# A change to a kernel

A Trainium2 kernel in Tile. Each change is traced through the code before it is run; then its result is given, and at the end why.

## The inputs

From the reference program:

~~~python
D_MODEL = 1024
BATCH = 1
SEQ = 1024
DEPTH = 2
CTX_LEN = 256
GRID_W = 64
MIX_W = D_MODEL
FOURIER_W = MIX_W // 4
FOURIER_GROUPS = 4
FOURIER_GD = FOURIER_W // FOURIER_GROUPS
POOL_W = MIX_W // 4
POOL_WINDOWS = (2, 4, 8, 16)
POOL_GD = POOL_W // len(POOL_WINDOWS)
ATTN_W = MIX_W - FOURIER_W - POOL_W
QK_DIM = 64
V_DIM = 2 * QK_DIM
N_HEADS = ATTN_W // V_DIM
QK_W = N_HEADS * 2 * QK_DIM
Q_BLOCK = 128
ROPE_THETA = 10000.0
EPS = 1e-6
A_OFF = 0
B_OFF = A_OFF + FOURIER_W
Q_OFF = B_OFF + POOL_W
K_OFF = Q_OFF + QK_W
V_OFF = K_OFF + QK_W
G_OFF = V_OFF + ATTN_W
IN_W = G_OFF + MIX_W
kernel_name = "hybrid_fourier_pool_diffattn_dit"
_drawn_inputs = setup_inputs
def setup_inputs(seed: int = 0) -> dict:
    key = jax.random.key(seed)
    ks = jax.random.split(key, 16)
    f32 = jnp.float32
    nrm = lambda k, shape: jax.random.normal(k, shape, dtype=f32)
    return {
        'x': nrm(ks[0], (BATCH, SEQ, D_MODEL)),
        'c': nrm(ks[1], (BATCH, D_MODEL)),
        'ctx': nrm(ks[2], (BATCH, CTX_LEN, D_MODEL)),
        'c_ctx': nrm(ks[3], (D_MODEL,)),
        'norm_g': 1.0 + 0.02 * nrm(ks[4], (DEPTH, D_MODEL)),
        'w_mod': nrm(ks[5], (DEPTH, D_MODEL, 3 * D_MODEL)) * D_MODEL ** -0.5,
        'b_mod': 0.02 * nrm(ks[6], (DEPTH, 3 * D_MODEL)),
        'w_in': nrm(ks[7], (DEPTH, D_MODEL, IN_W)) * D_MODEL ** -0.5,
        'w_fourier': nrm(ks[8], (DEPTH, FOURIER_GROUPS, FOURIER_GD, FOURIER_GD)) * FOURIER_GD ** -0.5,
        'w_pool': nrm(ks[9], (DEPTH, len(POOL_WINDOWS), POOL_GD, POOL_GD)) * POOL_GD ** -0.5,
        'pool_scale': 1.0 + 0.1 * nrm(ks[10], (DEPTH, POOL_W)),
        'qk_norm_g': 1.0 + 0.02 * nrm(ks[11], (DEPTH, 2, QK_DIM)),
        'lam_vecs': 0.1 * nrm(ks[12], (DEPTH, 4, QK_DIM)),
        'subln_g': 1.0 + 0.02 * nrm(ks[13], (DEPTH, V_DIM)),
        'w_out': nrm(ks[14], (DEPTH, MIX_W, D_MODEL)) * MIX_W ** -0.5,
    }
def setup_inputs(seed=0):
    import zlib
    import numpy as np
    out = dict(_drawn_inputs(seed))
    spreads = {}
    factors = {'norm_g': 4.325, 'qk_norm_g': 8.0, 'lam_vecs': 5.691, 'subln_g': 8.0}
    for name, (base, spread) in spreads.items():
        noise = np.random.default_rng([zlib.crc32(name.encode()), seed]).standard_normal(out[name].shape)
        drawn = base * np.exp(spread * noise) if base else spread * noise
        out[name] = jnp.asarray(drawn.astype(out[name].dtype))
    for name, factor in factors.items():
        out[name] = (out[name] * factor).astype(out[name].dtype)
    return out
~~~

## The kernel

This version passes the check below. Parts that the changes do not touch are left out, as marked.

~~~python
import math
import numpy as np
import concourse.bass as bass
import concourse.bacc as bacc
import concourse.tile as tile
from concourse import mybir
from concourse.bass_utils import run_bass_kernel_spmd
F32 = mybir.dt.float32
F32R = mybir.dt.float32r
AF = mybir.ActivationFunctionType
ALU = mybir.AluOpType
AX = mybir.AxisListType
PSUM = bass.MemoryType.PSUM
DRAM = bass.MemoryType.DRAM
D = 1024
SEQ = 1024
CTX = 256
NTOK = SEQ + CTX
KT = D // 128
NH = 4
EPS = 1e-6
MULT, ADD, SUB = ALU.mult, ALU.add, ALU.subtract
GATE_F, IN_A, GATE_P, IN_B, GATE_T0, GATE_T1, IN_K0, IN_K1, IN_Q0, IN_Q1, IN_V0, IN_V1 = range(12)
CHUNK_COL = [2048, 0, 2304, 256, 2560, 2816, 1024, 1280, 512, 768, 1536, 1792]
def build(tc, I, out):
    nc = tc.nc
    pe, act, dve, pool, sp = nc.tensor, nc.scalar, nc.vector, nc.gpsimd, nc.sync
    cpool = tc.alloc_tile_pool(name="const", bufs=1)
    big = tc.alloc_tile_pool(name="big", bufs=28)
    wp = tc.alloc_tile_pool(name="w", bufs=2)
    e2p = tc.alloc_tile_pool(name="e2", bufs=9)
    smp = tc.alloc_tile_pool(name="sm", bufs=12)
    PSP = {}
    drp = tc.alloc_tile_pool(name="dr", bufs=1, space=DRAM)
    cnt = [0]
    def nm(s):
        cnt[0] += 1
        return f"{s}_{cnt[0]}"
    def T5(shape, dt=F32):
        return big.tile(shape, dt, tag="t5", name=nm("t5"))
    def E2(shape=(128, 512), dt=F32):
        return e2p.tile(list(shape), dt, tag="e2", name=nm("e2"))
    def SM(n=1, dt=F32):
        return smp.tile([128, n], dt, tag=f"sm{n}", name=nm("sm"), bufs=16 if n == 1 else 4)
    def ps_phase(which):
        if PSP:
            PSP["pool"].release()
        PSP["pool"] = tc.alloc_tile_pool(name=nm("ps"), bufs=8 if which == "A" else 2, space=PSUM, reuse_waits="tile")
    def PS(dt=F32):
        return PSP["pool"].tile([128, 1536], dt, tag="S", name=nm("S"))
    def PX(dt=F32, n=512):
        return PSP["pool"].tile([128, n], dt, tag="x", name=nm("x"))
    def C(shape, name, dt=F32):
        return cpool.tile(shape, dt, name=name)
    cT = C([128, KT, 2], "cT")
    sp.dma_start(cT, I["cT"])
    ident = C([128, 128], "ident")
# ... lines 58 to 62 left out
    identR = C([128, 128], "identR", F32R)
# ... lines 64 to 66 left out
    mhalf = C([128, 8], "mhalf")
# ... lines 68 to 70 left out
    pooledge = C([128, 2, 16], "pooledge")
    act.dma_start(pooledge, I["pooledge"])
    pscT = C([128, 2, 2], "pscT")
    act.dma_start(pscT, I["pscT"])
    sc = C([128, KT, 2], "sc")
    th = SM(16)
    act.activation(th, cT.rearrange("p k t -> p (k t)"), AF.Tanh, scale=0.5)
    dve.scalar_tensor_tensor(sc.rearrange("p k t -> p (k t)"), th, 1.0, cT.rearrange("p k t -> p (k t)"), ADD, MULT)
    dve.tensor_scalar(sc, sc, 0.5, None, MULT)
    shiftT = [C([128, KT, 2], f"shiftT{l}") for l in range(2)]
    scaleT = [C([128, KT, 2], f"scaleT{l}") for l in range(2)]
    lamneg = [C([128, 1], f"lamneg{l}") for l in range(2)]
# ... lines 83 to 88 stand in the diff
        lam_init = 0.8 - 0.6 * math.exp(-0.3 * l)
        lv = E2([128, 4, 64])
        act.dma_start(lv.rearrange("p a b -> p (a b)"), I["lam"][l:l + 1].partition_broadcast(128)[:, 0, :])
        pr = E2([128, 2, 64])
        dve.tensor_tensor(pr, lv[:, 0:4:2, :], lv[:, 1:4:2, :], MULT)
        s2 = SM(2)
        dve.tensor_reduce(s2, pr, AX.X, ADD)
        act.activation(s2, s2, AF.Exp)
        t = SM(1)
        dve.tensor_tensor(t, s2[:, 1:2], s2[:, 0:1], SUB)
        dve.tensor_scalar(lamneg[l], t, -lam_init, None, ADD)
        sg = E2([128, 128])
        act.dma_start(sg, I["subln"][l:l + 1].partition_broadcast(128)[:, 0, :])
        dve.tensor_scalar(sublnR[l], sg, 0.5 * (1.0 - lam_init), None, MULT)
    def mod_finish(l, k, sh, scl):
        n = sh.shape[1]
        def cols(t, o):
            return t[:, l, o + k:o + k + n].unsqueeze(2).to_broadcast([128, n, 2])
        dve.tensor_tensor(shiftT[l][:, k:k + n, :], sh, cols(bmodT, 0), ADD)
        t = SM(16)
        tv = t.rearrange("p (k t) -> p k t", t=2)[:, 0:n, :]
        dve.tensor_tensor(tv, scl, cols(bmodT, 8), ADD)
        dve.tensor_scalar(tv, tv, 1.0, None, ADD)
        dve.tensor_tensor(scaleT[l][:, k:k + n, :], tv, cols(ngT, 0), MULT)
# ... lines 113 to 119 stand in the diff
    def mod0_mm(k, ws):
        ps = PX()
        psv = ps[:, 0:4].rearrange("p (c t) -> p c t", t=2)
        for i in range(2):
            for kk in range(KT):
                pe.matmul(psv[:, i, :], lhsT=ws[i][:, kk, :], rhs=sc[:, kk, :], start=(kk == 0), stop=(kk == KT - 1))
        mod_finish(0, k, psv[:, 0:1, :], psv[:, 1:2, :])
    def mod_acc(src, c0, sides, res, eng2=None):
        acc = T5([128, 2, 512])
        res.append(acc)
        ws = []
# ... lines 131 to 137 left out
        for kp in range(KT // 2):
            for k in range(2 * kp, 2 * kp + 2):
                for s in sides:
                    a, w, sk = acc[:, s, :], ws[kp][:, k % 2, :], sc[:, k, s:s + 1]
                    if k == 0:
                        dve.tensor_scalar(a, w, sk, None, MULT)
                    else:
                        dve.scalar_tensor_tensor(a, w, sk, a, MULT, ADD)
            if kp + 2 < KT // 2:
                load(kp + 2)
            yield
    def gate_rows(l, src, c0, sides):
        for hf in range(2):
            accs = []
            yield from mod_acc(src, c0 + hf * 512, sides, accs)
# ... lines 153 to 158 stand in the diff
                sp.dma_start(growd[l][s][:, hf * 512:hf * 512 + 512], bm)
    def mod1():
        m1 = C([128, 2, KT, 2], "m1")
        m1v = m1.rearrange("p a k t -> p (a k) t")
# ... lines 163 to 168 stand in the diff
                for s in range(2):
                    pe.matmul(psv[:, ct, s:s + 1], lhsT=accs[0][:, s, ct * 128:ct * 128 + 128],
                              rhs=ones[:, 0:1], start=True, stop=True)
# ... lines 172 to 223 stand in the diff
        for k in range(KT):
            proj_T_k(ps, H, W, ct, ntok, k)
        return ps
    def proj_tok(H, W, npair, post):
        for p in range(npair):
            bank = PX()
            for i in range(2):
                j = 2 * p + i
                n = 0
                for k in range(KT):
                    for hi, wi in ((0, 0), (0, 1), (1, 0)):
                        pe.matmul(bank[:, i * 256:i * 256 + 256], lhsT=H[k][hi][:, j * 128:j * 128 + 128],
                                  rhs=W[wi][:, k, :], start=(n == 0), stop=(n == 3 * KT - 1))
                        n += 1
            post(p, bank)
    def fourier_tabs(l):
        tabs = [E2([128, 4, 128]) for _ in range(5)]
        for i in range(4):
            sp.dma_start(tabs[i], I["dft"][:, i])
        sp.dma_start(tabs[4], I["dftc"])
        return tabs
    def fourier_mix(l, ct):
        cs = E2([128, 4, 128])
        sp.dma_start(cs[:, 0:2, :], I["cd"])
        sp.dma_start(cs[:, 2, :], I["wfb"][l, ct])
        M = T5([128, 3, 256])
        ps = PX()
        for i in range(2):
            pe.matmul(ps[:, i * 128:i * 128 + 128], lhsT=cs[:, i, :], rhs=cs[:, 2, :], start=True, stop=True)
        act.activation(M[:, 0, 0:128], ps[:, 0:128], AF.Copy)
        act.activation(M[:, 0, 128:256], ps[:, 128:256], AF.Copy, scale=-1.0)
        act.activation(M[:, 1, 0:128], ps[:, 128:256], AF.Copy)
        act.activation(M[:, 1, 128:256], ps[:, 0:128], AF.Copy)
        pool.tensor_scalar(M[:, 2, :], M[:, 1, :], -1.0, 0.0, MULT, ADD)
        return M
    def fourier_fft(A, ntok):
        RT = math.sqrt(0.5)
        F = T5([128, 10, 128])
# ... lines 262 to 284 left out
    def fourier_mm(F, M, tabs, gs, ntok):
        zf = T5([128, NTOK])
        nh = 3 if ntok > SEQ else 2
        def part1(half):
            ks = range(half * 4, half * 4 + (4 if half < 2 else 2))
            U = T5([128, 4, 256])
            for kp in range(0, len(ks), 2):
                ps = PX()
                for i in range(2):
                    tm = TERMS[ks[kp + i]]
                    for n, (zi, mi) in enumerate(tm):
                        pe.matmul(ps[:, i * 256:i * 256 + 256], lhsT=F[:, zi, :], rhs=M[:, mi, :],
                                  start=(n == 0), stop=(n == len(tm) - 1))
                act.activation(U[:, kp:kp + 2, :].rearrange("p a b -> p (a b)"), ps, AF.Copy)
            return U
        def part2(half, U):
            py = PX()
            for i in range(4 if half < 2 else 2):
                if half < 2:
                    co, si = tabs[half][:, i, :], tabs[2 + half][:, i, :]
                else:
                    co, si = tabs[4][:, i, :], tabs[4][:, 2 + i, :]
                pe.matmul(py[:, i * 128:i * 128 + 128], lhsT=U[:, i, 0:128], rhs=co, start=True, stop=False)
                pe.matmul(py[:, i * 128:i * 128 + 128], lhsT=U[:, i, 128:256], rhs=si, start=False, stop=True)
            if half < 2:
                def v(t):
                    return t[:, 0:SEQ].rearrange("p (b a) -> p a b", a=8)[:, half * 4:half * 4 + 4, :]
                yv = py.rearrange("p (a b) -> p a b", a=4)
            else:
                def v(t):
                    return t[:, SEQ:NTOK].rearrange("p (b a) -> p a b", a=2)
                yv = py[:, 0:256].rearrange("p (a b) -> p a b", a=2)
            dve.tensor_tensor(v(zf), yv, v(gs), MULT)
        Us = [part1(0)]
        for half in range(nh):
            if half + 1 < nh:
                Us.append(part1(half + 1))
            part2(half, Us[half])
        hi = T5([128, NTOK], F32R)
        lo = T5([128, NTOK], F32R)
# ... lines 325 to 333 stand in the diff
        for c0, L in ((0, SEQ), (SEQ, CTX)):
            if c0 >= ntok:
                continue
            Lp = L + 16
            new = T5 if c0 == 0 else E2
# ... lines 339 to 341 left out
            for q0 in range(0, L, 512):
                m = min(512, L - q0)
                ps = PX()
# ... lines 345 to 355 left out
            for part, t in ((slice(0, 64), s2), (slice(64, 128), s4)):
                ed = SM(16)
                for e0, o in ((8, 0), (L, 8)):
                    dve.tensor_tensor(ed[part, o:o + 8], t[part, e0:e0 + 8], pooledge[part, ct, o:o + 8], MULT)
                    dve.tensor_tensor(ed[part, o:o + 8], ed[part, o:o + 8], u[part, e0:e0 + 8], SUB)
                dve.scalar_tensor_tensor(u[part, 8:8 + L], t[part, 8:8 + L], poolw[part, ct:ct + 1],
                                         u[part, 8:8 + L], MULT, SUB)
                for e0, o in ((8, 0), (L, 8)):
                    dve.tensor_copy(u[part, e0:e0 + 8], ed[part, o:o + 8])
            dve.tensor_tensor(u[:, 8:8 + L], u[:, 8:8 + L], gs[:, c0:c0 + L], MULT)
            zs.append((u, c0, L))
        hi = T5([128, NTOK], F32R)
        lo = T5([128, NTOK], F32R)
        for u, c0, L in zs:
# ... lines 370 to 381 stand in the diff
            for p, (c0, m) in zip(ps, cols(ntokA)):
                act.activation(t[:, c0:c0 + m], p[:, :m], AF.Tanh, scale=0.5)
                dve.scalar_tensor_tensor(g[:, c0:c0 + m], t[:, c0:c0 + m], 1.0, p[:, :m], ADD, MULT)
            return g
        def copy_post(ps):
            t = T5([128, NTOK])
            for p, (c0, m) in zip(ps, cols(ntokA)):
# ... lines 389 to 475 stand in the diff
                    for zi, wi in ((0, 0), (0, 1), (1, 0)):
                        pe.matmul(ps, lhsT=zr[k][zi][:, j * 128:j * 128 + 128], rhs=W[wi][:, k, :],
                                  start=(n == 0), stop=(n == 11))
# ... lines 479 to 493 stand in the diff
                t = E2([128, 8, 64])
# ... lines 495 to 612 stand in the diff
            for m in range(2):
                for f in range(2):
# ... lines 615 to 621 stand in the diff
            j, h = u
            s = st[u]
            k0, nk = rng(j)
            S = PS()
# ... lines 626 to 632 stand in the diff
            nb = SM(1)
            rqs = rq[:, j, 2 * h + m:2 * h + m + 1]
            dve.tensor_scalar(nb, mx, rqs, -1.0, MULT, MULT)
            s["S"] = s.get("S", []) + [(S, nb, rqs)]
        def expo(u, m):
            s = st[u]
            k0, nk = rng(u[0])
            S, nb, rqs = s["S"][m]
            p = T5([128, NTOK])
            ls = SM(1)
            act.activation(p[:, :nk], S[:, :nk], AF.Exp, bias=nb, scale=rqs, accum_out=ls)
            s["p"].append(p)
# ... lines 645 to 662 stand in the diff
            if t0 >= nkt:
                return
            if t0 == 0:
                s["PT"] = T5([128, 10, 128])
            n = min(4, nkt - t0)
            ps = PX()
            for i in range(n):
                pe.transpose(ps[:, i * 128:i * 128 + 128], s["p"][0][:, (t0 + i) * 128:(t0 + i + 1) * 128], ident)
            act.activation(s["PT"][:, t0:t0 + n, :].rearrange("p a b -> p (a b)"), ps[:, :n * 128], AF.Copy)
        def pv(u):
            j, h = u
            s = st[u]
            k0, nk = rng(j)
            kt0, nkt = k0 // 128, nk // 128
            o = PX()
            for t in range(nkt):
                pe.matmul(o[:, 0:128], lhsT=s["PT"][:, t, :], rhs=vv[h][:, kt0 + t, :], start=(t == 0), stop=(t == nkt - 1))
            osq = e2p.tile([128, 128], F32, tag="osq", name=nm("osq"), bufs=1)
# ... lines 681 to 705 stand in the diff
                for zz, wi in ((s["zh"], 0), (s["zh"], 1), (s["zl"], 0)):
                    pe.matmul(ps, lhsT=zz[:, k, :], rhs=Wa[hf][wi][:, k, :], start=(n == 0), stop=(n == 11))
# ... lines 708 to 730 stand in the diff
                p_trans(old, 4)
            if 1 in fin:
                z_trans(fin[1])
            if 2 in fin:
                out_proj(fin[2], 0)
            if 3 in fin:
                out_proj(fin[3], 1)
# ... lines 738 to 754 stand in the diff
def _tables():
    f4 = np.float32
    rows = SEQ // 64
    inv = (f4(10000.0) ** (-np.arange(0, 32, 2, dtype=f4) / f4(32))).astype(f4)
    row = np.repeat(np.arange(rows), 64).astype(f4)
# ... lines 760 to 781 left out
    for b in range(2):
        sl = slice(64 * b, 64 * b + 64)
# ... lines 784 to 789 left out
    for g, w in enumerate((2, 4, 8, 16)):
        ct, p0 = g // 2, 64 * (g % 2)
        lo, hi = w // 2, w - w // 2 - 1
# ... lines 793 to 801 left out
def _layout(x, c, ctx, c_ctx, norm_g, w_mod, b_mod, w_in, w_fourier, w_pool, pool_scale,
            qk_norm_g, lam_vecs, subln_g, w_out):
    A = lambda v: np.asarray(v)
# ... lines 805 to 808 left out
    wm = A(w_mod)
# ... lines 810 to 816 left out
    wi = A(w_in)
    cols = []
    for ch in range(12):
        cc = np.arange(CHUNK_COL[ch], CHUNK_COL[ch] + 256)
        if ch in (IN_K0, IN_K1, IN_Q0, IN_Q1):
            cc = cc.reshape(4, 64)[:, perm].reshape(256)
# ... lines 823 to 825 left out
    for key, src in (("wfb", A(w_fourier)), ("wpb", A(w_pool))):
# ... lines 827 to 839 left out
def kernel(**inputs):
    arrays = _layout(**inputs)
    nc = bacc.Bacc("TRN2", target_bir_lowering=False, num_devices=1)
    I = {k: nc.dram_tensor(f"in_{k}_dram", v.shape, mybir.dt.from_np(v.dtype), kind="ExternalInput").ap()
# ... lines 844 to 849 left out
~~~

## The check

Each version is built for the chip and then run in the instruction-level simulator with its race detector on. The run must end, and the outputs must be finite and agree with the reference within bounds. A version can fail by a data race, a semaphore race, a deadlock, NaN or inf, wrong values, a read of memory that it has not written, or a refusal by the build. The simulator fills memory that was never written with NaN and refuses most reads of bytes that still belong to an earlier tile. Tile gives a tile its slot at its first write; tiles of one tag take their slots in the order in which the code first writes them, while other ready work may be reordered; a deadlock over slots is found when the kernel is built. The race detector takes semaphore waits and drains, with what follows from them, as order. Queue order serves between TensorE's matmuls and transposes, except in the row-tile case below; on another engine it does not order a compute instruction's write after an earlier compute instruction's read, whatever the distance. It also counts as data races, when nothing orders them, two engines on one PSUM bank and 32-partition quadrant, reads included; two matmuls from different row tiles of one tiling mode into one bank and quadrant; and two Pool instructions in which different Q7 cores both read or both write the same 16 partitions, the cores being counted from each operand's start partition. A wait on an engine's compute instruction covers its earlier compute instructions. Most reads of SBUF or PSUM bytes last written under another tensor's name are refused, padding included.

## Change 1, to the kernel above

~~~diff
--- before.py
+++ after.py
@@ -83,6 +83,8 @@
     sublnR = [C([128, 128], f"subln{l}") for l in range(2)]
     xpart = [drp.tile([10, 128, D], F32, name=f"xpart{l}") for l in range(2)]
     x1 = drp.tile([10, 128, D], F32, name="x1")
+    qd = [drp.tile([10, 128, 512], F32, name=f"qd{l}") for l in range(2)]
+    r1 = C([128, 10], "r1")
     gsd = [drp.tile([10, 128, 512], F32, name=f"gsd{l}") for l in range(2)]
     growd = [[drp.tile([128, D], F32, name=f"growd{l}_{t}") for t in range(2)] for l in range(2)]
     def lam_setup(l):
@@ -113,7 +115,7 @@
     def mod0_load(k):
         ws = []
         for i in range(2):
-            w = T5([128, KT, 128]) if i else wp.tile([128, KT, 128], F32, tag="st", name=nm("wm"), bufs=2)
+            w = T5([128, KT, 128])
             sp.dma_start(w, I["wmA"][8 * i + k])
             ws.append(w)
         return ws
@@ -153,6 +155,7 @@
             for s in sides:
                 bm = E2()
                 sp.dma_start(bm, I["bmodg"][l:l + 1, hf * 512:hf * 512 + 512].partition_broadcast(128)[:, 0, :])
+                yield
                 ps = PX()
                 pe.matmul(ps, lhsT=ones, rhs=accs[0][:, s, :], start=True, stop=True)
                 dve.tensor_tensor(bm, ps, bm, ADD)
@@ -163,6 +166,7 @@
         for q in range(4):
             accs = []
             yield from mod_acc(I["wmB"], q * 512, (0, 1), accs)
+            yield
             ps = PX()
             psv = ps[:, 0:8].rearrange("p (c t) -> p c t", t=2)
             for ct in range(4):
@@ -172,52 +176,71 @@
             dve.tensor_copy(m1v[:, 4 * q:4 * q + 4, :], psv)
         mod_finish(1, 0, m1[:, 0], m1[:, 1])
         yield from gate_rows(1, I["wmB"], 2048, (0,))
-    def x_norm(src, j):
+    def x_load(src, j):
         x = T5([128, D])
         sp.dma_start(x, src[j])
+        return x
+    def x_rms(x, r):
         ss = SM(2)
         for hf in range(2):
             sq = E2()
             act.activation(sq, x[:, hf * 512:hf * 512 + 512], AF.Square, accum_out=ss[:, hf:hf + 1])
-        r = SM(1)
         pool.tensor_tensor(r, ss[:, 0:1], ss[:, 1:2], ADD)
         pool.tensor_scalar(r, r, 1.0 / D, EPS, MULT, ADD)
         pool.tensor_tensor(r, r, mhalf[:, 0:1], ALU.pow)
-        dve.tensor_scalar(x, x, r, None, MULT)
-        return x
-    GROUPS = ((2, (8, 9), 1), (0, (0, 1, 2, 3), 0), (1, (4, 5, 6, 7), 0))
-    def h_block(l, k, xn, H):
-        for g, tiles, s in GROUPS:
-            n = 128 * len(tiles)
-            c0 = tiles[0] * 128
-            ps = PX()
-            for i, j in enumerate(tiles):
-                pe.transpose(ps[:, i * 128:i * 128 + 128], xn[j][:, k * 128:k * 128 + 128], ident)
-            hf = E2()
-            dve.tensor_scalar(hf[:, :n], ps[:, :n], scaleT[l][:, k, s:s + 1], shiftT[l][:, k, s:s + 1], MULT, ADD)
-            act.activation(H[k][0][:, c0:c0 + n], hf[:, :n], AF.Copy)
-            eng = dve if g == 2 else pool
-            eng.tensor_tensor(H[k][1][:, c0:c0 + n], hf[:, :n], H[k][0][:, c0:c0 + n].bitcast(F32), SUB)
-    wn = [0]
-    def load_w(src, a, b):
-        hi = wp.tile([128, a, b], F32R, tag="wh", name=nm("wh"))
-        lo = wp.tile([128, a, b], F32R, tag="wl", name=nm("wl"))
-        for hf in range(2):
-            st = wp.tile([128, a // 2, b], F32, tag="st", name=nm("st"), bufs=2)
-            sp.dma_start(st, src[:, hf * (a // 2):(hf + 1) * (a // 2), :])
-            sl = slice(hf * (a // 2), (hf + 1) * (a // 2))
-            act.activation(hi[:, sl, :], st, AF.Copy)
-            wn[0] += 1
-            (pool if wn[0] % 2 else dve).tensor_tensor(lo[:, sl, :], st, hi[:, sl, :].bitcast(F32), SUB)
-        return hi, lo
+    GROUPS = {0: (0, 1, 2, 3), 1: (4, 5, 6, 7), 2: (8, 9)}
+    def h_block(l, k, g, xn, H):
+        tiles = GROUPS[g]
+        s = 1 if g == 2 else 0
+        n = 128 * len(tiles)
+        c0 = tiles[0] * 128
+        ps = PX()
+        for i, j in enumerate(tiles):
+            pe.transpose(ps[:, i * 128:i * 128 + 128], xn[j][:, k * 128:k * 128 + 128], ident)
+        hf = E2()
+        dve.tensor_scalar(hf[:, :n], ps[:, :n], scaleT[l][:, k, s:s + 1], shiftT[l][:, k, s:s + 1], MULT, ADD)
+        act.activation(H[k][0][:, c0:c0 + n], hf[:, :n], AF.Copy)
+        eng = dve if g == 2 else pool
+        eng.tensor_tensor(H[k][1][:, c0:c0 + n], hf[:, :n], H[k][0][:, c0:c0 + n].bitcast(F32), SUB)
+    wsrc = []
+    for l in range(2):
+        wsrc += [(I["w_in"][l, c], 8, 256) for c in (GATE_F, IN_A, GATE_P, IN_B, GATE_T0, GATE_T1)]
+        wsrc += [(I["w_out"][l, 0, hf], 4, 512) for hf in range(2)]
+        wsrc += [(I["w_in"][l, c], 8, 256) for c in (IN_K0, IN_K1, IN_Q0, IN_Q1, IN_V0, IN_V1)]
+        wsrc += [(I["w_out"][l, 1, hf], 4, 512) for hf in range(2)]
+    wst, wready = [], []
+    def w_dma():
+        if wsrc:
+            src, a, b = wsrc.pop(0)
+            sts = []
+            for hf in range(2):
+                st = wp.tile([128, a // 2, b], F32, tag="st", name=nm("st"), bufs=2)
+                sp.dma_start(st, src[:, hf * (a // 2):(hf + 1) * (a // 2), :])
+                sts.append(st)
+            wst.append((sts, a, b))
+    def w_split():
+        if wst:
+            sts, a, b = wst.pop(0)
+            hi = wp.tile([128, a, b], F32R, tag="wh", name=nm("wh"))
+            lo = wp.tile([128, a, b], F32R, tag="wl", name=nm("wl"))
+            for hf, st in enumerate(sts):
+                sl = slice(hf * (a // 2), (hf + 1) * (a // 2))
+                act.activation(hi[:, sl, :], st, AF.Copy)
+                (pool if hf else dve).tensor_tensor(lo[:, sl, :], st, hi[:, sl, :].bitcast(F32), SUB)
+            wready.append((hi, lo))
+    def w_get():
+        w_split()
+        w_dma()
+        return wready.pop(0)
     def cols(ntok):
         return [(c0, min(512, ntok - c0)) for c0 in range(0, ntok, 512)]
-    def proj_T_k(ps, H, W, ct, ntok, k):
+    def proj_T_k(ps, H, W, ct, ntok, k, only=None):
         n = 3 * k
         for wi, hi in ((0, 0), (0, 1), (1, 0)):
             for p, (c0, m) in zip(ps, cols(ntok)):
-                pe.matmul(p[:, :m], lhsT=W[wi][:, k, ct * 128:ct * 128 + 128],
-                          rhs=H[k][hi][:, c0:c0 + m], start=(n == 0), stop=(n == 3 * KT - 1))
+                if only is None or c0 // 512 in only:
+                    pe.matmul(p[:, :m], lhsT=W[wi][:, k, ct * 128:ct * 128 + 128],
+                              rhs=H[k][hi][:, c0:c0 + m], start=(n == 0), stop=(n == 3 * KT - 1))
             n += 1
     def proj_T(H, W, ct, ntok):
         ps = [PX() for _ in cols(ntok)]
@@ -325,9 +348,7 @@
         act.activation(hi[:, :ntok], zf[:, :ntok], AF.Copy)
         pool.tensor_tensor(lo[:, :ntok], zf[:, :ntok], hi[:, :ntok].bitcast(F32), SUB)
         return hi, lo
-    def pooling(l, ct, gs, b, ntok):
-        wpb = E2([128, 128])
-        sp.dma_start(wpb, I["wpb"][l, ct])
+    def pooling(l, ct, wpb, gs, b, ntok):
         psc = SM(1)
         dve.tensor_scalar(psc, pscT[:, l, ct:ct + 1], 0.5, None, MULT)
         zs = []
@@ -370,12 +391,11 @@
             act.activation(hi[:, c0:c0 + L], u[:, 8:8 + L], AF.Copy)
             pool.tensor_tensor(lo[:, c0:c0 + L], u[:, 8:8 + L], hi[:, c0:c0 + L].bitcast(F32), SUB)
         return hi, lo
-    def layer(l, src, dst):
+    def layer(l, src, dst, carry):
         full = l == 0
         ntokA = NTOK if full else SEQ
         npA = ntokA // 256
-        def w_in(chunk):
-            return load_w(I["w_in"][l, chunk], 8, 256)
+        nA = ntokA // 128
         def gate_post(ps):
             t = T5([128, NTOK])
             g = T5([128, NTOK])
@@ -389,87 +409,142 @@
                 act.activation(t[:, c0:c0 + m], p[:, :m], AF.Copy)
             return t
         ps_phase("A")
-        H = [[T5([128, NTOK], F32R) for _ in range(2)] for _ in range(KT)]
-        ws = mod0_load(0) if full else None
-        xn = {}
-        for g, tiles, s in GROUPS:
-            for j in tiles:
-                xn[j] = x_norm(src, j)
-        W = w_in(GATE_F) if not full else None
-        psg = [[PX() for _ in cols(ntokA)] for _ in range(2)]
-        for k in range(KT):
-            if full:
-                mod0_mm(k, ws)
-                if k < KT - 1:
-                    ws = mod0_load(k + 1)
-            h_block(l, k, xn, H)
-            if not full and k > 0:
+        H = [None] * KT
+        def newH(k):
+            if H[k] is None:
+                H[k] = [T5([128, NTOK], F32R) for _ in range(2)]
+        if full:
+            ws, xn = {}, {}
+            for k, js in enumerate(((), (8, 9), (0, 1), (2, 3), (4, 5), (6, 7))):
+                ws[k] = mod0_load(k)
+                for j in js:
+                    xn[j] = x_load(src, j)
+            for k in (6, 7):
+                ws[k] = mod0_load(k)
+            w_dma()
+            def norm(*js):
+                for j in js:
+                    r = SM(1)
+                    x_rms(xn[j], r)
+                    dve.tensor_scalar(xn[j], xn[j], r, None, MULT)
+            mod0_mm(0, ws[0])
+            mod0_mm(1, ws[1])
+            norm(8, 9)
+            mod0_mm(2, ws[2])
+            norm(0, 1)
+            mod0_mm(3, ws[3])
+            norm(2, 3)
+            mod0_mm(4, ws[4])
+            norm(4, 5)
+            mod0_mm(5, ws[5])
+            norm(6, 7)
+            order = ["h0", "m6", "h1", "m7", "w", "h2", "g0", "h3", "g1", "h4", "g2", "h5", "g3", "h6", "g4", "h7", "g5", "g6", "g7"]
+            psg = None
+            for o in order:
+                k = int(o[1:] or 0)
+                if o[0] == "m":
+                    mod0_mm(k, ws[k])
+                elif o[0] == "w":
+                    w_split()
+                    w_dma()
+                    W = wready.pop(0)
+                    psg = [[PX() for _ in cols(ntokA)] for _ in range(2)]
+                elif o[0] == "h":
+                    newH(k)
+                    for g in (2, 0, 1):
+                        h_block(l, k, g, xn, H)
+                else:
+                    for ct in range(2):
+                        proj_T_k(psg[ct], H, W, ct, ntokA, k)
+            w_split()
+            w_dma()
+        else:
+            xn = carry
+            for k in range(KT):
+                newH(k)
+                h_block(l, k, 0, xn, H)
+                if k == 1:
+                    w_split()
+                    w_dma()
+                    W = wready.pop(0)
+            psg = [[PX() for _ in cols(ntokA)] for _ in range(2)]
+            for k in range(KT):
                 for ct in range(2):
-                    proj_T_k(psg[ct], H, W, ct, ntokA, k - 1)
-        if full:
-            W = w_in(GATE_F)
-        for ct in range(2):
-            for k in (range(KT) if full else (KT - 1,)):
-                proj_T_k(psg[ct], H, W, ct, ntokA, k)
+                    proj_T_k(psg[ct], H, W, ct, ntokA, k, (0,))
+                h_block(l, k, 1, xn, H)
+                if k == 1:
+                    w_split()
+                    w_dma()
+            for k in range(KT):
+                for ct in range(2):
+                    proj_T_k(psg[ct], H, W, ct, ntokA, k, (1,))
+                h_block(l, k, 2, xn, H)
+        tabs = fourier_tabs(l)
+        Ms = [fourier_mix(l, ct) for ct in range(2)]
         gF = [gate_post(p) for p in psg]
-        W = w_in(IN_A)
-        Wn = w_in(GATE_P)
-        bg = gate_rows(0, I["wmG"], 0, (0, 1)) if full else iter(())
+        W = w_get()
         FF = []
         for ct in range(2):
             ps = proj_T(H, W, ct, ntokA)
             a = copy_post(ps)
             FF.append(fourier_fft(a, ntokA))
-            for _ in range(8):
-                next(bg, None)
-        W = Wn
-        Wn = w_in(IN_B)
-        tabs = fourier_tabs(l)
+        W = w_get()
         gP, zr = [], []
         for ct in range(2):
-            M = fourier_mix(l, ct)
             gP.append(gate_post(proj_T(H, W, ct, ntokA)))
-            zr.append(fourier_mm(FF[ct], M, tabs, gF[ct], ntokA))
-        for _ in bg:
-            pass
-        W = Wn
-        Wn = w_in(GATE_T0)
+            zr.append(fourier_mm(FF[ct], Ms[ct], tabs, gF[ct], ntokA))
+        wpb = [E2([128, 128]) for _ in range(2)]
+        for ct in range(2):
+            sp.dma_start(wpb[ct], I["wpb"][l, ct])
         lam_setup(l)
-        bb = [copy_post(proj_T(H, W, ct, ntokA)) for ct in range(2)]
+        bg = gate_rows(0, I["wmG"], 0, (0, 1)) if full else iter(())
+        W = w_get()
+        bb = []
+        for ct in range(2):
+            ps = proj_T(H, W, ct, ntokA)
+            for _ in range(3):
+                next(bg, None)
+            bb.append(copy_post(ps))
         def tok_gate(c):
             def post(p, bank):
                 t = E2()
                 act.activation(t, bank, AF.Tanh, scale=0.5)
                 g = E2()
                 dve.scalar_tensor_tensor(g, t, 1.0, bank, ADD, MULT)
-                g2 = E2([128, 4, 128])
-                pool.tensor_tensor(g2, g.rearrange("p (a b) -> p a b", b=128),
+                pool.tensor_tensor(g.rearrange("p (a b) -> p a b", b=128), g.rearrange("p (a b) -> p a b", b=128),
                                    sublnR[l].unsqueeze(1).to_broadcast([128, 4, 128]), MULT)
                 for i in range(2):
-                    sp.dma_start(gsd[l][2 * p + i, :, c * 256:c * 256 + 256],
-                                 g2[:, 2 * i:2 * i + 2, :].rearrange("p a b -> p (a b)"))
+                    sp.dma_start(gsd[l][2 * p + i, :, c * 256:c * 256 + 256], g[:, i * 256:i * 256 + 256])
+                for _ in range(2):
+                    next(bg, None)
             return post
-        W = Wn
-        Wn = w_in(GATE_T1)
+        W = w_get()
         proj_tok(H, W, npA, tok_gate(0))
-        zr.append(pooling(l, 0, gP[0], bb[0], ntokA))
-        W = Wn
-        Wn = load_w(I["w_out"][l, 0, 0], 4, 512)
+        for _ in bg:
+            pass
+        W = w_get()
+        zr.append(pooling(l, 0, wpb[0], gP[0], bb[0], ntokA))
         proj_tok(H, W, npA, tok_gate(1))
-        zr.append(pooling(l, 1, gP[1], bb[1], ntokA))
+        zr.append(pooling(l, 1, wpb[1], gP[1], bb[1], ntokA))
         bg = mod1() if full else iter(())
+        xs = []
+        def r_load(n):
+            if n < 2 * nA:
+                hf, j = divmod(n, nA)
+                x = E2()
+                sp.dma_start(x, src[j][:, hf * 512:hf * 512 + 512])
+                xs.append(x)
+        r_load(0)
+        r_load(1)
         for hf in range(2):
-            W = Wn
-            Wn = load_w(I["w_out"][l, 0, 1], 4, 512) if hf == 0 else w_in(IN_K0)
+            W = w_get()
             sl = slice(hf * 512, hf * 512 + 512)
             grow = []
             for s in range(2 if full else 1):
                 g = E2()
                 sp.dma_start(g, growd[l][s][:, sl])
                 grow.append(g)
-            for j in range(ntokA // 128):
-                x = E2()
-                sp.dma_start(x, src[j][:, sl])
+            for j in range(nA):
                 ps = PX()
                 n = 0
                 for k in range(4):
@@ -479,15 +554,17 @@
                         n += 1
                 t = E2()
                 dve.tensor_tensor(t, ps, grow[0 if j < 8 else 1], MULT)
-                dve.tensor_tensor(x, t, x, ADD)
+                x = xs.pop(0)
+                pool.tensor_tensor(x, t, x, ADD)
+                r_load(hf * nA + j + 2)
                 sp.dma_start(xpart[l][j][:, sl], x)
                 if j % 2:
                     next(bg, None)
         gq = e2p.tile([128, 256], F32, tag="gq", name=nm("gq"), bufs=1)
-        act.dma_start(gq, I["qkg"][l:l + 1].partition_broadcast(128)[:, 0, :])
+        sp.dma_start(gq, I["qkg"][l:l + 1].partition_broadcast(128)[:, 0, :])
         rt = [E2([128, 8, 64]) for _ in range(2)]
-        act.dma_start(rt[0], I["rcos"])
-        act.dma_start(rt[1], I["rsin"])
+        sp.dma_start(rt[0], I["rcos"])
+        sp.dma_start(rt[1], I["rsin"])
         tabs = []
         for qk in range(2):
             for cs in range(2):
@@ -495,118 +572,97 @@
                 o = (qk * 2 + cs) * 64
                 pool.tensor_tensor(t, rt[cs], gq[:, o:o + 64].unsqueeze(1).to_broadcast([128, 8, 64]), MULT)
                 tabs.append(t)
-        def qk_post(qk, c, dstt, rq):
+        rq = smp.tile([128, 10, 8], F32, tag="rq", name=nm("rq"), bufs=1)
+        ks = {}
+        def qk_post(qk, c):
             def post(p, bank):
                 sq = E2()
                 act.activation(sq, bank, AF.Square)
                 ss = SM(8)
                 dve.tensor_reduce(ss, sq.rearrange("p (a b) -> p a b", b=64), AX.X, ADD)
                 pool.tensor_scalar(ss, ss, 1.0 / 64, EPS, MULT, ADD)
+                pool.tensor_tensor(ss, ss, mhalf, ALU.pow)
                 if qk == 0:
-                    r8 = SM(8)
-                    pool.tensor_tensor(r8, ss, mhalf, ALU.pow)
                     pool.tensor_scalar(rq[:, 2 * p:2 * p + 2, 4 * c:4 * c + 4],
-                                       r8.rearrange("p (a b) -> p a b", b=4), 0.125, 0.0, MULT, ADD)
-                else:
-                    pool.tensor_tensor(ss, ss, mhalf, ALU.pow)
+                                       ss.rearrange("p (a b) -> p a b", b=4), 0.125, 0.0, MULT, ADD)
                 b3 = bank.rearrange("p (t m e) -> p t m e", t=2, m=4)
                 t1 = E2([128, 2, 4, 64])
                 if p < 4:
                     cg = tabs[qk * 2][:, 2 * p:2 * p + 2, :].unsqueeze(2).to_broadcast([128, 2, 4, 64])
                     dve.tensor_tensor(t1, b3, cg, MULT)
-                    t2 = E2([128, 2, 4, 64])
+                    t2 = sq.rearrange("p (t m e) -> p t m e", t=2, m=4)
                     for o in range(2):
                         sg = tabs[qk * 2 + 1][:, 2 * p:2 * p + 2, 32 * o:32 * o + 32].unsqueeze(2)
                         dve.tensor_tensor(t2[:, :, :, 32 * o:32 * o + 32], b3[:, :, :, 32 * (1 - o):32 * (1 - o) + 32],
                                           sg.to_broadcast([128, 2, 4, 32]), MULT)
-                    if qk == 1:
-                        pool.tensor_tensor(t1, t1, t2, ADD)
-                    else:
-                        for hh in range(2):
-                            pool.tensor_tensor(
-                                dstt[2 * c + hh][:, 2 * p:2 * p + 2, :].rearrange("p t (m e) -> p t m e", m=2),
-                                t1[:, :, 2 * hh:2 * hh + 2, :], t2[:, :, 2 * hh:2 * hh + 2, :], ADD)
+                    pool.tensor_tensor(t1, t1, t2, ADD)
                 else:
-                    o = qk * 128
-                    g = gq[:, o:o + 64].unsqueeze(1).to_broadcast([128, 8, 64])
+                    g = gq[:, qk * 128:qk * 128 + 64].unsqueeze(1).to_broadcast([128, 8, 64])
                     dve.tensor_tensor(t1.rearrange("p t m e -> p (t m) e"), bank.rearrange("p (a e) -> p a e", e=64), g, MULT)
-                    if qk == 0:
-                        for hh in range(2):
-                            pool.tensor_scalar(
-                                dstt[2 * c + hh][:, 2 * p:2 * p + 2, :].rearrange("p t (m e) -> p t m e", m=2),
-                                t1[:, :, 2 * hh:2 * hh + 2, :], 1.0, 0.0, MULT, ADD)
-                if qk == 1:
-                    sv = ss.rearrange("p (t m) -> p t m", t=2)
-                    for hh in range(2):
-                        dve.tensor_tensor(
-                            dstt[2 * c + hh][:, 2 * p:2 * p + 2, :].rearrange("p t (m e) -> p t m e", m=2),
-                            t1[:, :, 2 * hh:2 * hh + 2, :],
-                            sv[:, :, 2 * hh:2 * hh + 2].unsqueeze(3).to_broadcast([128, 2, 2, 64]), MULT)
+                if qk == 0:
+                    for i in range(2):
+                        sp.dma_start(qd[l][2 * p + i, :, c * 256:c * 256 + 256], t1[:, i].rearrange("p m e -> p (m e)"))
+                else:
+                    dve.tensor_tensor(t1.rearrange("p t m e -> p (t m) e"), t1.rearrange("p t m e -> p (t m) e"),
+                                      ss.unsqueeze(2).to_broadcast([128, 8, 64]), MULT)
+                    for m in range(4):
+                        kd = ks[4 * c + m][:, 2 * p:2 * p + 2, :]
+                        act.activation(kd[:, :, 0:64], t1[:, :, m, :], AF.Copy)
+                        (dve if m % 2 else pool).tensor_tensor(kd[:, :, 64:128], t1[:, :, m, :], kd[:, :, 0:64].bitcast(F32), SUB)
+                for _ in range(2 if qk else 1):
+                    next(bg, None)
             return post
-        kk = [T5([128, 10, 128]) for _ in range(NH)]
         for c in range(2):
-            W = Wn
-            Wn = w_in(IN_K1 if c == 0 else IN_Q0)
-            pk = qk_post(1, c, kk, None)
-            def post(p, bank):
-                pk(p, bank)
-                next(bg, None)
-                next(bg, None)
-            proj_tok(H, W, 5, post)
+            W = w_get()
+            for m in range(4):
+                ks[4 * c + m] = T5([128, 10, 128], F32R)
+            proj_tok(H, W, 5, qk_post(1, c))
+        for c in range(2):
+            W = w_get()
+            proj_tok(H, W, npA, qk_post(0, c))
         for _ in bg:
             pass
-        qq = [T5([128, 10, 128]) for _ in range(NH)]
-        rq = smp.tile([128, 10, 8], F32, tag="rq", name=nm("rq"), bufs=1)
-        for c in range(2):
-            W = Wn
-            Wn = w_in(IN_Q1 if c == 0 else IN_V0)
-            proj_tok(H, W, npA, qk_post(0, c, qq, rq))
         vv = [T5([128, 10, 128]) for _ in range(NH)]
         for c in range(2):
-            W = Wn
-            Wn = w_in(IN_V1) if c == 0 else None
+            W = w_get()
             def post(p, bank):
                 bv = bank.rearrange("p (t h e) -> p t h e", t=2, h=2)
                 for hh in range(2):
                     act.activation(vv[2 * c + hh][:, 2 * p:2 * p + 2, :], bv[:, :, hh, :], AF.Copy)
             proj_tok(H, W, 5, post)
         kT = []
-        for h in range(NH):
-            kts = [T5([128, NTOK], F32R) for _ in range(2)]
-            for half in range(2):
-                ks = T5([128, 5, 2, 128], F32R)
-                kv = kk[h][:, half * 5:half * 5 + 5, :].rearrange("p t (m e) -> p t m e", m=2)
-                dve.tensor_copy(ks[:, :, :, 0:64], kv)
-                pool.tensor_tensor(ks[:, :, :, 64:128], kv, ks[:, :, :, 0:64].bitcast(F32), SUB)
-                for m in range(2):
-                    for j0, n in ((0, 4), (4, 1)):
-                        ps = PX(F32R)
-                        for i in range(n):
-                            pe.transpose(ps[:, i * 128:i * 128 + 128], ks[:, j0 + i, m, :], identR)
-                        o = (half * 5 + j0) * 128
-                        if m:
-                            dve.tensor_copy(kts[m][:, o:o + n * 128], ps[:, :n * 128].bitcast(F32))
-                        else:
-                            act.activation(kts[m][:, o:o + n * 128], ps[:, :n * 128].bitcast(F32), AF.Copy)
-            kT.append(kts)
+        for m in range(8):
+            kt = T5([128, NTOK], F32R)
+            for t0, n in ((0, 4), (4, 4), (8, 2)):
+                ps = PX(F32R)
+                for i in range(n):
+                    pe.transpose(ps[:, i * 128:i * 128 + 128], ks[m][:, t0 + i, :], identR)
+                if (3 * m + t0 // 4) % 2:
+                    dve.tensor_copy(kt[:, t0 * 128:(t0 + n) * 128], ps[:, :n * 128].bitcast(F32))
+                else:
+                    act.activation(kt[:, t0 * 128:(t0 + n) * 128], ps[:, :n * 128].bitcast(F32), AF.Copy)
+            kT.append(kt)
         ps_phase("B")
-        Wa = [load_w(I["w_out"][l, 1, hf], 4, 512) for hf in range(2)]
+        Wa = [w_get()]
+        Wa.append(wready.pop(0))
         grow = [T5([128, D]) for _ in range(2 if full else 1)]
         for s, g in enumerate(grow):
             sp.dma_start(g, growd[l][s])
         st = {}
+        def q_load(j):
+            q = E2()
+            sp.dma_start(q, qd[l][j])
+            gsr = E2()
+            sp.dma_start(gsr, gsd[l][j])
+            st[j] = dict(g=gsr, q=q)
         def q_split(u):
             j, h = u
             qs = e2p.tile([128, 2, 192], F32R, tag="qs", name=nm("qs"), bufs=2)
-            qv = qq[h][:, j, :].rearrange("p (m e) -> p m e", m=2)
+            qv = st[j]["q"][:, h * 128:h * 128 + 128].rearrange("p (m e) -> p m e", m=2)
             dve.tensor_copy(qs[:, :, 0:64], qv)
             dve.tensor_tensor(qs[:, :, 64:128], qv, qs[:, :, 0:64].bitcast(F32), SUB)
             dve.tensor_copy(qs[:, :, 128:192], qs[:, :, 0:64].bitcast(F32))
             st[u] = dict(qs=qs, p=[], l=[])
-            if h == 0:
-                gsr = E2()
-                sp.dma_start(gsr, gsd[l][j])
-                st[j] = dict(g=gsr, z=E2())
         def q_trans(u):
             s = st[u]
             ps = PX(F32R)
@@ -615,7 +671,7 @@
                     o = (m * 2 + f) * 128
                     pe.transpose(ps[:, o:o + 128], s["qs"][:, m, 64 * f:64 * f + 128], identR)
             s["qT"] = E2([128, 4, 128], F32R)
-            dve.tensor_copy(s["qT"].rearrange("p a b -> p (a b)"), ps.bitcast(F32))
+            act.activation(s["qT"].rearrange("p a b -> p (a b)"), ps.bitcast(F32), AF.Copy)
         def rng(j):
             return (SEQ, CTX) if j >= 8 else (0, NTOK)
         def score(u, m):
@@ -626,7 +682,7 @@
             for f in range(2):
                 for c in range(k0, k0 + nk, 512):
                     n = min(512, k0 + nk - c)
-                    pe.matmul(S[:, c - k0:c - k0 + n], lhsT=s["qT"][:, m * 2 + f, :], rhs=kT[h][m][:, c:c + n],
+                    pe.matmul(S[:, c - k0:c - k0 + n], lhsT=s["qT"][:, m * 2 + f, :], rhs=kT[2 * h + m][:, c:c + n],
                               start=(f == 0), stop=(f == 1))
             mx = SM(1)
             dve.tensor_reduce(mx, S[:, :nk], AX.X, ALU.max)
@@ -645,18 +701,21 @@
             s["l"].append(ls)
         def combine(u):
             s = st[u]
-            k0, nk = rng(u[0])
+            nk = rng(u[0])[1]
             p, ll = s["p"], s["l"]
             rec = SM(1)
             dve.reciprocal(rec, ll[1])
             cc = SM(1)
             dve.tensor_scalar(cc, ll[0], lamneg[l], rec, MULT, MULT)
+            cut = min(512, nk)
+            dve.scalar_tensor_tensor(p[0][:, :cut], p[1][:, :cut], cc, p[0][:, :cut], MULT, ADD)
+            if cut < nk:
+                pool.tensor_scalar(p[1][:, cut:nk], p[1][:, cut:nk], cc, 0.0, MULT, ADD)
+                pool.tensor_tensor(p[0][:, cut:nk], p[0][:, cut:nk], p[1][:, cut:nk], ADD)
             le = SM(1)
             pool.tensor_tensor(le, ll[0], ll[0], MULT)
             pool.tensor_scalar(le, le, EPS, 0.0, MULT, ADD)
             s["le"] = le
-            pool.tensor_scalar(p[1][:, :nk], p[1][:, :nk], cc, 0.0, MULT, ADD)
-            pool.tensor_tensor(p[0][:, :nk], p[0][:, :nk], p[1][:, :nk], ADD)
         def p_trans(u, t0):
             s = st[u]
             nkt = rng(u[0])[1] // 128
@@ -681,25 +740,31 @@
             ss = SM(1)
             act.activation(osq, o[:, 0:128], AF.Square, accum_out=ss)
             r = SM(1)
-            dve.scalar_tensor_tensor(r, ss, 1.0 / 128, s["le"], MULT, ADD)
+            pool.tensor_scalar(r, ss, 1.0 / 128, s["le"], MULT, ADD)
             pool.tensor_tensor(r, r, mhalf[:, 0:1], ALU.pow)
-            sl = slice(h * 128, h * 128 + 128)
-            dve.scalar_tensor_tensor(st[j]["z"][:, sl], o[:, 0:128], r, st[j]["g"][:, sl], MULT, MULT)
+            s["o"], s["r"] = o, r
+        def z_out(u):
+            j, h = u
+            s = st[u]
+            g = st[j]["g"][:, h * 128:h * 128 + 128]
+            dve.scalar_tensor_tensor(g, s["o"][:, 0:128], s["r"], g, MULT, MULT)
         def z_trans(j):
             s = st[j]
             ps = PX()
             for h in range(NH):
-                pe.transpose(ps[:, h * 128:h * 128 + 128], s["z"][:, h * 128:h * 128 + 128], ident)
+                pe.transpose(ps[:, h * 128:h * 128 + 128], s["g"][:, h * 128:h * 128 + 128], ident)
             zh = E2([128, 4, 128], F32R)
             zl = E2([128, 4, 128], F32R)
             act.activation(zh.rearrange("p a b -> p (a b)"), ps, AF.Copy)
             dve.tensor_tensor(zl.rearrange("p a b -> p (a b)"), ps, zh.rearrange("p a b -> p (a b)").bitcast(F32), SUB)
             s["zh"], s["zl"] = zh, zl
+        def out_load(j):
+            st[j]["x"] = T5([128, D])
+            sp.dma_start(st[j]["x"], xpart[l][j])
         def out_proj(j, hf):
             s = st[j]
             sl = slice(hf * 512, hf * 512 + 512)
-            xo = E2()
-            sp.dma_start(xo, xpart[l][j][:, sl])
+            x = s["x"]
             ps = PX()
             n = 0
             for k in range(4):
@@ -708,23 +773,38 @@
                     n += 1
             t = E2()
             dve.tensor_tensor(t, ps, grow[1 if j >= 8 else 0][:, sl], MULT)
-            dve.tensor_tensor(xo, t, xo, ADD)
-            sp.dma_start(dst[j][:, sl], xo)
+            pool.tensor_tensor(x[:, sl], t, x[:, sl], ADD)
+            if hf:
+                sp.dma_start(dst[j], x)
+        def tile_rms(j):
+            x_rms(st[j]["x"], r1[:, j:j + 1])
+            if j in (4, 5, 6, 7):
+                dve.tensor_scalar(st[j]["x"], st[j]["x"], r1[:, j:j + 1], None, MULT)
+                kept[j] = st[j]["x"]
+        kept = {}
         units = [(j, h) for j in ((8, 9) if full else ()) + tuple(range(8)) for h in range(NH)]
         N = len(units)
+        q_load(units[0][0])
         q_split(units[0])
         q_trans(units[0])
         q_split(units[1])
-        for i in range(N + 5):
+        for i in range(N + 7):
             cur = units[i] if i < N else None
             old = units[i - 2] if 0 <= i - 2 < N else None
+            prev = units[i - 1] if 0 <= i - 1 < N else None
             nxt = units[i + 1] if i + 1 < N else None
-            fin = {d: units[i - 2 - d][0] for d in (1, 2, 3)
+            fin = {d: units[i - 2 - d][0] for d in range(5)
                    if 0 <= i - 2 - d < N and units[i - 2 - d][1] == NH - 1}
+            if cur and cur[1] == 1 and i + 3 < N:
+                q_load(units[i + 3][0])
+            if old and old[1] == 2:
+                out_load(old[0])
             if old:
                 p_trans(old, 0)
             if cur:
                 score(cur, 0)
+            if prev:
+                combine(prev)
             if nxt:
                 q_trans(nxt)
             if old:
@@ -738,17 +818,30 @@
             if cur:
                 expo(cur, 0)
                 score(cur, 1)
+            if i + 2 < N:
+                q_split(units[i + 2])
             if old:
                 p_trans(old, 8)
                 pv(old)
             if cur:
                 expo(cur, 1)
-                combine(cur)
-            if i + 2 < N:
-                q_split(units[i + 2])
+            if old:
+                z_out(old)
+            if full and 4 in fin:
+                tile_rms(fin[4])
+            if full and i == N + 1:
+                for j in (0, 1, 2, 3):
+                    kept[j] = x_load(dst, j)
+        if full:
+            for j in (0, 1, 2, 3):
+                dve.tensor_scalar(kept[j], kept[j], r1[:, j:j + 1], None, MULT)
+            for j in (8, 9):
+                kept[j] = x_load(dst, j)
+                dve.tensor_scalar(kept[j], kept[j], r1[:, j:j + 1], None, MULT)
+        return kept
     with tc.manual_schedule():
-        layer(0, I["x"], x1)
-        layer(1, x1, out)
+        carry = layer(0, I["x"], x1, None)
+        layer(1, x1, out, carry)
     PSP["pool"].release()
     for p in (drp, smp, e2p, wp, big, cpool):
         p.release()
~~~

### Trace

**Step 1. The diff in order.**
- `qd` (DRAM) and `r1` [128,10] (SBUF) are added.
- `mod0_load` takes both tiles from `t5`.
- `gate_rows` and `mod1` yield before their matmuls.
- `x_norm` becomes `x_load` plus `x_rms`; `h_block` takes one group.
- `load_w` becomes a queue (`wsrc`, `wst`, `wready`) over tags `st`, `wh`, `wl`.
- `proj_T_k` gains `only`; `pooling` takes `wpb` from outside.
- Phase A is reordered: layer 1 starts from `carry`, and `tabs` and `Ms` come early.
- `tok_gate` multiplies in place; residual rows are prefetched through `xs`.
- Q goes through `qd`; K is split straight into eight `ks`.
- Phase B moves `combine` and `z_out`, overwrites `g`, and keeps x tiles for layer 1.

**Step 2. Space.** No tag of `big`, `w`, `e2` or `sm` is new, and `st` was already 4096 B. The growth is `r1`: 40 B, 64 padded. The sum in bytes:
- big 28*5120 = 143360
- w 2*8192 + 2*8192 + 2*4096 = 40960
- e2 9*2048 + 512 + 1024 + 2*1536 = 23040
- sm about 512+128+128+256+320 = 1344
- const about 3616, some tiles estimated from use

This gives about 212320 against about 212,800. It fits, though some declarations are left out.

**Step 3. Weight queue.** Does each `W` match its chunk, and do two slots suffice?
- First `w_dma`: c0 in `wst`.
- "w": split c0, load c1, pop c0 (GATE_F). The later `w_split(); w_dma()` gives `wready=[c1]`, `wst=[c2]`.
- `w_get`: split c2, load c3, pop c1 (IN_A). In general popping cN splits cN+1, whose `wh` slot is that of cN-1, already consumed by earlier matmuls.
- Middle: w_out hf 0 and 1 are c6 and c7; K0 is c8; V1 is c13.
- `Wa = [w_get()]` splits c15 and pops c14; `wready.pop(0)` gives c15. Two are live and c16 stays in `st`.
- Layer 1, k==1: split c16 after the last `out_proj`, pop c16. The final pop c31 finds it split when c30 was popped.

Each `st` pair is consumed by a split before the next `w_dma`.

**Step 4. t5 slots at layer 0's start.** The loads take 16 weight and 10 x tiles, 26 of 28. `newH(0)` comes after `mod0_mm` 0 to 5 freed 12, so 14+2 are live. After m6 and m7 there are 10 x plus at most 16 H, 26.

**Step 5. t5 through phase A.**
- `Ms` 2, `gF` 2: 20 plus a temporary.
- Second `fourier_fft`: 16+2+2+1 plus a and F = 23, plus unseen temporaries.
- `fourier_mm`, ct=0: 16+2+2+2+1 (`gP`) plus zf and two U = 26. ct=1: 16+2 (`zr`)+1+1+1+2, plus three, again 26.
- `bb` with `gate_rows`: 16+4+2+2 plus acc and two weight tiles = 27, taking two prefetched loads as `load(kp + 2)` suggests. `for _ in bg` ends this before `pooling`.
- w_out with `mod1`: 16+8+3 = 27. K and Q: 16+8+3 = 27.
- V: `for _ in bg: pass` precedes `vv`, so 16+8+4 = 28 exactly. H dies at V1, before `kT` is written.

**Step 6. e2 slots in phase A.** `fourier_tabs` now holds five of nine while `fourier_fft` runs; formerly it followed the FFT. Four remain after `cs` is consumed. The FFT's body is left out, so any e2 temporaries cannot be counted. This place stays open. Elsewhere: w_out has `grow` 2 and three x = 5. Table building has `rt` 2 and four tables = 6. `qk_post` has four tables, sq, t1 and bm = 7.

**Step 7. PSUM, phase A.** `psg` holds six banks in layer 0. `h_block` and `fourier_mix` use the other two, one tile at a time. Layer 1 holds four. With `only=(0,)` each accumulation owns a whole bank and has `start` at k=0. The Trainium skill's PSUM page says a first matmul clears bits over its bank and quadrants; no other group shares these banks. H columns 0:512 exist for all k before the `(0,)` pass, and columns 512:1024 before `(1,)`.

**Step 8. Q and K data.** `qd` columns are `c*256 + (m e)`, m of four. `q_split` reads `h*128 + m*64`, and h = 2c+hh gives the same place. The scale sits in `rq` at 4c+2hh+m = 2h+m. K tile `4*c + m` is 2h+m, matching `kT[2 * h + m]`. t2 reuses sq after `tensor_reduce`. The VectorE page warns that its drain does not order data, but both views belong to one tile, whose dependencies Tile tracks. The two halves of t2 cover all 64 columns before the add.

**Step 9. Phase B order.** Is p[0] combined before it is transposed? `combine(prev)` at i precedes `p_trans(old, 0)` at i+1. Last unit: combined at N, `pv` and `z_out` at N+1, z_trans at N+2, output halves at N+3 and N+4, `tile_rms(7)` at N+5. The loop reaches N+6. `le` exists before `pv`. Pool receives only SBUF operands, since o is read by ScalarE and VectorE. With nk=256, cut is 256 and the Pool tail is skipped.

**Step 10. Phase B slots.**
- e2 at cur (j+1,h1): q 2, g 3, qT 2 = 7. At h2: q 1, g 3, qT 2, zh and zl = 8. At h3: q 1, g 2, qT 2, zh, zl, t = 8.
- `x`-tag PSUM: o lives from `pv` to `z_out` with no PX between.
- `qs`: `q_trans(nxt)` precedes `q_split(units[i + 2])`, two slots.
- t5: kT 8, vv 4, grow 2, p and PT 4, x 2, kept at most 2 more = 22. Loads for tiles 0 to 3 keep it under 28.

**Step 11. Carry.** Tiles 4 to 7 are scaled after the `dst[j]` DMA that reads them; Tile orders that write. Tiles 0 to 3, 8 and 9 are reread from `x1`, long since written, and `r1[:, j]` is set by `tile_rms` for all ten. Layer 1's residual reads unscaled `src`. Layer 1 peaks at 10+16 = 26 while building H.

**Step 12. DRAM rows.** `growd[0]` is finished before w_out; `growd[1][0]` comes from `mod1`, exhausted before V. The `gsd` and `qd` rows for layer 1's tiles 0 to 7 are written with npA=4 before phase B reads them.

**Step 13. Weighing.** No fault follows from the printed lines. The riskiest access is the write of `vv` at 28 of 28 slots, closed by `for _ in bg: pass`. The residual doubt is a slot deadlock in e2 through the unseen FFT temporaries. The forecast is a pass.

Verdict before the run: it passes the check (chance of passing: 77 in 100).

### Result

The version passed the check.

## Why change 1 passed

A near version deadlocked:

~~~text
DeadlockException: Deadlock detected!
Tile st_633_5024 (needed by I-5025, InstDMACopy from kernel.py::218) is waiting for a slot of tag 'st' of pool 'w' (bufs=2); all of that tag's slots are held by st_629_5014, st_630_5016.
Tile wh_631_5018 (needed by I-5020, InstActivation from kernel.py::228) is waiting for a slot of tag 'wh' of pool 'w' (bufs=2); all of that tag's slots are held by wh_585_4603, wh_627_5008.
If the tiles on a line above must be live at the same time, raise bufs= for their tag or give some of them another tag.
  line 941, in kernel: with tile.TileContext(nc) as tc:
~~~

From that version to this one:

~~~diff
--- before.py
+++ after.py
@@ -645,6 +645,4 @@
         ps_phase("B")
         Wa = [w_get()]
-        w_split()
-        w_dma()
         Wa.append(wready.pop(0))
         grow = [T5([128, D]) for _ in range(2 if full else 1)]
~~~

The tightest place is where attention takes both `w_out` halves at once.

Counting `wsrc` from c0, `wready=[c14]` and `wst=[c15]` before `Wa = [w_get()]`. That call splits c15, loads c16 and returns c14. `Wa.append(wready.pop(0))` then takes c15 with no further split. Both `wh` slots are live until the last `out_proj`. The next load waits in the two `st` tiles until layer 1's `w_split()` at `k == 1`, after those matmuls.

The near version has `w_split()` and `w_dma()` between the two takings. Its split of c16 needs a third `wh` slot, and its load of c17 needs `st` slots that only this split can free. The message shows both: `wh_631_5018` waits on `wh_585_4603` and `wh_627_5008` (likely c14 and c15), and `st_633_5024` waits on `st_629_5014` and `st_630_5016` (likely c16's halves). The `out_proj` matmuls that would free `wh` come later in the code.

The rule comes from the message, the check's description of Tile and the kernel's `with tc.manual_schedule():`: a tile waits for a slot of its tag, here `bufs=2`, first writes of a tag follow code order, and each engine issues its instructions in the order written, so c16's split holds up the later work on its engine that `out_proj` needs. The near version yields no program, so nothing of it reaches a chip.

The trace in hindsight. Step 3 decided it: "Two are live and c16 stays in `st`" is exactly the state that the near version breaks. Its recount holds: c14 and c15 are `Wa`, and c16 is split only in layer 1. Step 13 ranks `vv` at 28 of 28 as the riskiest place, while the run of the near version shows the `wh` and `st` queue to be at least as tight. Step 6 left the FFT's e2 temporaries open because those lines are left out; the successful build settles that no slot deadlock arises there. Step 2's total used estimated constants, and Step 5 relied on an unseen `load` for two prefetched tiles; the build settles that the space and slots suffice.

To carry over. When weight loading becomes a prefetch queue over tags with two slots under `tc.manual_schedule()`, list the live and staged chunks at the place that takes two chunks at once, and check that no split that needs a third slot, and no load whose slots only such a split can free, is issued there before the first of them is consumed.
